# One transformer block with Macaron feed-forwards, windowed attention, pooling and embedding gate

A Trainium2 kernel in raw Bass, and a series of changes to it. Each change is traced through the code, then its result is given.

The kernel runs two feed-forward phases around a mixer phase of attention and pooling, then a gated embedding update, on two halves of 512 tokens. SP loads weight units through two raw buffers, the Pool engine splits them into high and low parts in numbered slots, and the tensor engine multiplies them into PSUM banks. ACT does squares, square roots, activations and copies, while the vector engine does reciprocals, products, splits and residual adds. In the mixer phase every engine but SP walks one list, PLAN, each doing its own part of a step, and counting semaphores order the parts. The sums of the norms, the query and key normalisations and the transposes of the values share `sum_bank`, whose order of use is the list BANK7.

## The inputs

The reference program's inputs, by name, type and shape:

~~~text
x: float32 [1, 1024, 1024]
p: float32 [1, 1, 1024, 256]
ffn1_norm: float32 [1, 1024]
ffn1_w_gu: float32 [1, 1024, 5632]
ffn1_w_down: float32 [1, 2816, 1024]
mix_norm: float32 [1, 1024]
w_in: float32 [1, 1024, 1280]
q_norm: float32 [1, 64]
k_norm: float32 [1, 64]
rel_bias: float32 [32, 8]
sinks: float32 [1, 8]
pool_w: float32 [1, 4, 128, 128]
pool_scale: float32 [1, 512]
w_out: float32 [1, 1024, 1024]
ffn2_norm: float32 [1, 1024]
ffn2_w_gu: float32 [1, 1024, 5632]
ffn2_w_down: float32 [1, 2816, 1024]
ple_norm: float32 [1, 1024]
ple_w_gate: float32 [1, 1024, 1024]
ple_b_gate: float32 [1, 1024]
ple_w_proj: float32 [1, 256, 1024]
ple_post_norm: float32 [1, 1024]
~~~

## The kernel

This version passes the check below. Parts that the changes do not touch are left out, as marked.

~~~python
import math
from contextlib import ExitStack
import numpy as np
import concourse.bass as bass
from concourse import mybir
F32 = mybir.dt.float32
F32R = mybir.dt.float32r
ACT = mybir.ActivationFunctionType
ALU = mybir.AluOpType
P = 128
D_MODEL = 1024
SEQ = 1024
N_Q_HEADS = 8
N_KV_HEADS = 2
HEAD_DIM = 64
ATTN_WIDTH = N_Q_HEADS * HEAD_DIM
KV_WIDTH = N_KV_HEADS * HEAD_DIM
N_BUCKETS = 32
MAX_DISTANCE = 128
WINDOW = 128
POOL_WINDOWS = (2, 4, 8, 16)
POOL_WIDTH = D_MODEL // 2
D_FF = 2816
PLE_DIM = 256
MACARON_WEIGHT = 0.5
EPS = 1e-6
NEG_INF = -1e30
KT = D_MODEL // P
PT_TILES = PLE_DIM // P
HALF = SEQ // 2
NB = SEQ // P
HB = NB // 2
HPK = N_Q_HEADS // N_KV_HEADS
NG = len(POOL_WINDOWS)
HALO = max(POOL_WINDOWS)
FT = D_FF // P
GF = 2
GROUPS = FT // GF
UNIT = KT * P
SKEW = 3 * P
C_G = {"ffn1": 0, "mix": 8, "ffn2": 16, "ple": 24, "post": 32}
C_BGATE, C_PSCALE, C_QN, C_KN, C_SINK, C_EPS, C_EPSQ = 40, 48, 52, 53, 54, 62, 63
N_SMALL = 64
C_GAIN = [C_G["ffn1"], C_G["mix"], C_G["ffn2"], C_G["ple"]]
K_ID, K_ONES, K_BLK, K_RC = 0, P, 2 * P, 3 * P
N_CONST = K_RC + NG * HALO
W_PROJ, W_FFN1 = 0, 2
FFN_UNITS = 3 * FT
W_IN = W_FFN1 + FFN_UNITS
N_IN = 10
W_OUT = W_IN + N_IN
W_FFN2 = W_OUT + KT
W_GATE = W_FFN2 + FFN_UNITS
N_UNITS = W_GATE + KT
NRAW = 2
N_MIXU = 2 * N_IN + 2 * KT
S_PROJ, S_POOLW = 0, 2
S_FFN1 = S_POOLW + 1
S_MIX = S_FFN1 + FFN_UNITS
S_FFN2 = S_MIX + N_MIXU
S_GATE = S_FFN2 + FFN_UNITS
EARLY = 3
LAG = 5
MIX_SLOTS = 2 * GF
DN_SLOT = 2 * GF
GU = 2 * FT
RES_FFN = 2 * KT * GROUPS
RES_MIX = 2 * KT
COL_Q, COL_K, COL_V, COL_U = 0, 4, 5, 6
POOLS = [(a, g) for a in (0, 1) for g in range(NG)]
def mix_plan():
    def win(a, what, i=0):
        return ("win", a, what, i)
    plan = [win(0, "k"), win(0, "v"), ("norm", 3), ("qks", 0, "k", 0), win(0, "q", 0), ("vt", 0)]
    def pooling(u):
        i = u // 2
        return [("pool", *POOLS[i])] + [("prep", *x) for x in POOLS[i + 1:i + 2]] if u % 2 == 0 else []
    order = [win(0, "q", t) for t in range(1, HPK)] + [win(0, "u", g) for g in range(NG)] + [win(1, "k")]
    tiles = [1] * HPK + [2] * HPK
    for j, step in enumerate(order):
        plan.append(step)
        if j < HPK:
            plan.append(("qks", 0, "q", j))
        plan += [("tile", 3, k) for k in range(sum(tiles[:j]), sum(tiles[:j + 1])) if k <= KT]
        if step == win(0, "u", 0):
            plan.append(("prep", 0, 0))
    fill = [win(1, "v")] + [win(1, "q", t) for t in range(HPK)] + [win(1, "u", g) for g in range(NG - 1)]
    ready = {0: [("qks", 1, "k", 0)], 1: [("vt", 1)], 2: [("qks", 1, "q", 0)], 3: [("qks", 1, "q", 1)],
             4: [("qks", 1, "q", 2)], 5: [("qks", 1, "q", 3)]}
    for u in range(NB):
        plan.append(("scores", u))
        plan += ready.get(u, [])
        plan.append(fill[u])
        plan += pooling(u)
        if u:
            plan.append(("pv", u - 1))
        plan.append(("probs", u))
    plan += [win(1, "u", NG - 1), ("pv", NB - 1)]
    for u in range(NB, 2 * NB):
        g = u - NB
        plan += [("scores", u), ("wout", 0, g)]
        plan += pooling(u)
        if u > NB:
            plan.append(("pv", u - 1))
        plan.append(("probs", u))
    plan += [("wouts",), ("pv", 2 * NB - 1), ("norm", 4)]
    for d in range(KT):
        plan.append(("wout", 1, d))
        if d:
            plan += [("tile", 4, k) for k in range(2 * d - 2, 2 * d) if k <= KT]
    return plan
PLAN = mix_plan()
WIN_ORDER = [[(s[2], s[3]) for s in PLAN if s[0] == "win" and s[1] == a] for a in (0, 1)]
assert all(len(x) == N_IN for x in WIN_ORDER)
def dram_unit(what, i):
    return W_IN + {"q": COL_Q, "k": COL_K, "v": COL_V, "u": COL_U}[what] + i
MAIN = [("proj", a, d) for a in (0, 1) for d in range(KT)]
MAIN += [s for s in PLAN if s[0] in ("win", "pool", "wout")]
MAIN += [("gate", a, d) for a in (0, 1) for d in range(KT)]
MAIN_AT = {s: n for n, s in enumerate(MAIN)}
MIXU = [s for s in PLAN if s[0] in ("win", "wout")]
MIXU_AT = {s: m for m, s in enumerate(MIXU)}
assert len(MIXU) == N_MIXU and N_MIXU % MIX_SLOTS == 0
N_GATE0 = MAIN_AT[("gate", 0, 0)]
def unit_of(step):
    return dram_unit(step[2], step[3]) if step[0] == "win" else W_OUT + step[2]
def freed_table():
    kinds = {"esq": 0, "act": 0, "lo": 0, "res": RES_FFN, "sig": 0}
    out = []
    for s in MAIN:
        if s[0] == "proj":
            k = "esq"
        elif s[0] == "win":
            k = "act"
        elif s[0] == "pool":
# ... lines 136 to 140 left out
        kinds[k] += 1
        out.append((k, kinds[k]))
    return out
FREED = freed_table()
BANK7 = [("norm", 0), ("norm", 1), ("e", 0), ("e", 1), ("norm", 2)]
BANK7 += [s for s in PLAN if s[0] in ("norm", "qks", "vt")] + [("norm", 5), ("norm", 6), ("norm", 7)]
BANK7_AT = {s: i for i, s in enumerate(BANK7)}
QKS = [s for s in PLAN if s[0] == "qks"]
QKS_AT = {s[1:]: i for i, s in enumerate(QKS)}
def program(nc, xT, pT, units, poolw, small, const, onehot, rel, band, e_dram, out):
    with ExitStack() as ctx:
# ... lines 152 to 162 left out
        for s in range(3 * GF):
            if s == DN_SLOT:
                dn_at = cursor[0]
            w_hi.append(place(f"w_hi{s}", (P, UNIT), F32R)[0])
            w_lo.append(place(f"w_lo{s}", (P, UNIT), F32R)[0])
        dn_end = cursor[0]
        raw = [place(f"raw{i}", (P, UNIT))[0] for i in range(NRAW)]
# ... lines 170 to 177 left out
        hn = [place(f"hn{i}", (P, HALF))[0] for i in range(2)]
        bias, bias_at = place("bias", (P, N_Q_HEADS, 2 * P))
        pw_hi, _ = place("pw_hi", (P, NG * P), F32R)
        pw_lo, _ = place("pw_lo", (P, NG * P), F32R)
# ... lines 182 to 196 left out
        UB = HALO + HALF
# ... lines 198 to 216 left out
        NEGM, SM, ES, DEN, RCP, MX = range(6)
        def col(c):
            return small_sb[:, c:c + 1]
        def tok(a):
            return slice(a * HALF, (a + 1) * HALF)
        def plain(ap):
            return ap.bitcast(F32)
        bank = [ctx.enter_context(nc.psum_tensor(f"bank{i}", [P, 512], F32)) for i in range(8)]
# ... lines 225 to 228 left out
        def sem(name):
            return ctx.enter_context(nc.semaphore(name))
# ... lines 231 to 266 left out
        def h_count(nrm, k):
            return KT * nrm + k + 1
        def sq_count(nrm, k):
            return KT * nrm + k + 1
        def acc_count(nrm, k):
            return (KT - 1) * nrm + k
# ... lines 273 to 278 left out
        def _(sp):
            def load(n, src, size=UNIT):
                if n >= NRAW:
                    sp.wait_ge(unit_split, n - NRAW + 1)
                sp.dma_start(raw[n % NRAW][:, 0:size], src).then_inc(raw_in[n % NRAW], 16)
            def ffn_loads(w0, s0, after):
                per = 3 * GF
                assert per % NRAW == 0
                for j in range(2 * GF):
                    load(s0 + j, units[w0 + j])
                with sp.Fori(0, GROUPS - 1) as g:
                    for j in range(per):
                        n = s0 + 2 * GF + j
                        sp.wait_ge(unit_split, g * per + (n - NRAW + 1))
                        src = units[bass.ds(g * per + (w0 + 2 * GF + j), 1), :, :].rearrange("a p n -> (a p) n")
                        sp.dma_start(raw[n % NRAW][:, :], src).then_inc(raw_in[n % NRAW], 16)
                for j in range(GF):
                    load(s0 + FFN_UNITS - GF + j, units[w0 + FFN_UNITS - GF + j])
                for j in range(2 * GF):
                    load(s0 + FFN_UNITS + j, units[after[j]])
            sp.dma_start(p_raw[:, :, :], pT.rearrange("(k p) t -> p k t", p=P)).then_inc(p_in, 16)
            for j in range(2):
                load(S_PROJ + j, units[W_PROJ + j])
            for h in range(N_Q_HEADS):
                sp.wait_ge(band_copied, h + 1)
                sp.dma_start(band[h], gband[h][:, :]).then_inc(band_out, 16)
            load(S_POOLW, poolw, NG * P)
            ffn_loads(W_FFN1, S_FFN1, [unit_of(s) for s in MIXU[:MIX_SLOTS]])
            for m in range(MIX_SLOTS, N_MIXU):
                load(S_MIX + m, units[unit_of(MIXU[m])])
            for i in range(4):
                sp.wait_ge(e_out[i], 16 * (2 * KT // 4))
            for a in (0, 1):
                sp.wait_ge(re_out[a], 16)
            sp.wait_ge(pv_made, 2 * NB)
            sp.wait_ge(pool_split, 2 * NG)
            sp.wait_ge(qk_normed, len(QKS))
            sp.wait_ge(scores_biased, HPK * 2 * NB)
            sp.dma_start(e_sb[0][:, :, :], e_dram[0, :, 0:KT, :]).then_inc(e_in[0], 16)
            for a in (0, 1):
                sp.dma_start(re_sb[:, a, :], e_dram[a, :, KT, :]).then_inc(e_in[a], 16)
            ffn_loads(W_FFN2, S_FFN2, [W_GATE + j for j in range(MIX_SLOTS)])
            sp.wait_ge(down_made, 2 * RES_FFN)
            sp.dma_start(e_sb[1][:, :, :], e_dram[1, :, 0:KT, :]).then_inc(e_in[1], 16)
            for m in range(MIX_SLOTS, 2 * KT):
                load(S_GATE + m, units[W_GATE + m % KT])
                if m >= MIX_SLOTS + 4:
                    store(sp, m - MIX_SLOTS - 4)
            for n in range(2 * KT - MIX_SLOTS - 4, 2 * KT):
                store(sp, n)
            sp.wait_ge(y_out, 16 * 2 * KT)
        @block.gpsimd
        def _(pool):
# ... lines 332 to 335 left out
            def unit(n, hi, lo, size=UNIT):
                pool.wait_ge(raw_in[n % NRAW], 16 * (n // NRAW + 1))
                split(raw[n % NRAW][:, 0:size], hi, lo, n + 1)
            def slot_unit(n, s):
                unit(n, w_hi[s][:, :], w_lo[s][:, :])
# ... lines 341 to 345 left out
            def pool_input(a, g):
                u, w, i = ub[:, g, :], POOL_WINDOWS[g], POOLS.index((a, g))
                if i:
                    pool.wait_ge(pool_in, i)
                pool.wait_ge(main_copied, copied(("win", a, "u", g)))
                s, t, reach = u, win_a[:, :], 1
                while reach < w:
# ... lines 353 to 367 left out
            def ffn_units(ph, s0):
# ... lines 369 to 373 left out
                            s, used, count = DN_SLOT + j, gate_made, g * (2 * GF) + (ph * GU + 1)
                        else:
                            s = j - GF
                            used, count = up_made, g * (2 * GF) + (ph * GU + GF + s // 2 + 1)
                        pool.wait_ge(used, count)
                        pool.wait_ge(raw_in[n % NRAW], g * (16 * per // NRAW) + 16 * (n // NRAW + 1))
                        pool.tensor_tensor(tick[:, :], zero[:, :], zero[:, :], ALU.add)
                        split(raw[n % NRAW][:, :], w_hi[s][:, :], w_lo[s][:, :], g * per + (n + 1))
                pool.wait_ge(gate_made, (ph + 1) * GU - 2 * GF + 1)
                for j in range(GF):
                    slot_unit(s0 + FFN_UNITS - GF + j, DN_SLOT + j)
                for s in range(MIX_SLOTS):
                    if s == 2:
                        a = acc[1][:, :]
                        for k in range(1, KT):
                            pool.wait_ge(square_made, sq_count(4 * ph + 3, k))
                            if k >= 2:
                                pool.wait_ge(squares_added, acc_count(4 * ph + 3, k - 1))
                            pool.tensor_tensor(a, a, sq[k % 2][:, :], ALU.add).then_inc(squares_added, 1)
                    pool.wait_ge(up_made, (ph + 1) * GU - GF + s // 2 + 1)
                    slot_unit(s0 + FFN_UNITS + s, s)
            pool.memset(zero[:, :], 0.0).then_inc(zero_made, 1)
            pool.wait_ge(zero_made, 1)
            for j in range(2):
                slot_unit(S_PROJ + j, DN_SLOT + j)
# ... lines 399 to 407 left out
            ffn_units(0, S_FFN1)
            pool.wait_ge(down_made, RES_FFN)
            link(pool.memset(ub[:, :, 0:HALO], 0.0))
            for step in PLAN:
                if step[0] in ("win", "wout"):
                    m = MIXU_AT[step] + MIX_SLOTS
                    pool.wait_ge(main_made, MAIN_AT[step] + 1)
# ... lines 415 to 424 left out
        def _(pe):
# ... lines 426 to 429 left out
            def wait_sum_bank(use):
                i = BANK7_AT[use]
                if i:
                    kind, *which = BANK7[i - 1]
                    done = {"e": e_std, "norm": std_made, "qks": qk_std, "vt": v_copied}[kind]
                    pe.wait_ge(done, (QKS_AT[tuple(which)] if kind == "qks" else which[0]) + 1)
            def wait_main_bank(n):
                if n >= 2:
                    kind, value = FREED[n - 2]
                    pe.wait_ge(freed_sem[kind], value)
            def norm_sum(nrm):
                pe.wait_ge(squares_added, acc_count(nrm, KT - 1))
                wait_sum_bank(("norm", nrm))
                pe.matmul(sum_bank[:, :], ones, acc[nrm % 2][:, :], start=True, stop=True).then_inc(sum_made, 1)
            def e_sums(a):
                pe.wait_ge(e_added[a], KT - 1)
                wait_sum_bank(("e", a))
                pe.matmul(sum_bank[:, :], ones, eacc[a][:, :], start=True, stop=True).then_inc(e_sum, 1)
            def terms(ps, s, a, ks, nrm=None, start=True, stop=True):
                for k in ks:
                    if nrm is not None:
                        pe.wait_ge(h_split, h_count(nrm, k))
                    c = slice(k * P, (k + 1) * P)
                    last = three(ps[:, :], w_hi[s][:, c], w_lo[s][:, c], h_hi[:, k, tok(a)], h_lo[:, k, tok(a)],
                                 start and k == ks[0], stop and k == ks[-1])
                return last
            def eight(ps, s, a, nrm=None):
                return terms(ps, s, a, range(KT), nrm)
            def ffn(ph, s0):
                per = 3 * GF
                def gate(g, i, nrm=None):
                    a, f = i // GF, i % GF
                    if nrm is None:
                        pe.wait_ge(h_split, h_count(4 * ph + a, KT - 1))
                    if i >= 2:
                        pe.wait_ge(product_made, g * (2 * GF) + (ph * GU + i - 1))
                    pe.wait_ge(unit_split, g * per + (s0 + 2 * f + 1))
                    eight(gate_bank[i % 2], 2 * f, a, nrm).then_inc(gate_made, 1)
                def up(g, i):
                    a, f = i // GF, i % GF
                    pe.wait_ge(unit_split, g * per + (s0 + 2 * f + 2))
                    eight(up_bank[i % 2], 2 * f + 1, a).then_inc(up_made, 1)
                def gate_up(g, i, nrm=None):
                    gate(g, i, nrm)
                    up(g, i)
                def down_tiles(g, a, tiles, fs, banks=down_bank):
                    for d in tiles:
                        r = a * KT + d
                        if banks is last_bank:
                            used, ps = (r - len(banks) if d >= len(banks) else None), banks[d % len(banks)]
                        else:
                            used, ps = (r - len(banks) if r >= len(banks) else None), banks[r % len(banks)]
                        if used is not None and fs[0] == 0:
                            pe.wait_ge(res_added, g * (2 * KT) + (ph * (RES_FFN + RES_MIX) + used + 1))
                        c = slice(d * P, (d + 1) * P)
                        for f in fs:
                            last = three(ps[:, :], w_hi[DN_SLOT + f][:, c], w_lo[DN_SLOT + f][:, c],
                                         act_hi[:, f, tok(a)], act_lo[:, f, tok(a)], f == 0, f == GF - 1)
                        if fs[-1] == GF - 1:
                            last.then_inc(down_made, 1)
                def down(g, a):
                    pe.wait_ge(act_split, g * (2 * GF) + (ph * GU + GF * (a + 1)))
                    pe.wait_ge(unit_split, g * per + (s0 + per))
                    down_tiles(g, a, range(KT), range(GF))
                if ph == 0:
                    pe.wait_ge(band_copied, N_Q_HEADS)
                    pe.wait_ge(e_square, 2 * KT - 1)
                else:
                    pe.wait_ge(res_added, RES_FFN + RES_MIX - 1)
                gate_up(0, 0, nrm=4 * ph)
                norm_sum(4 * ph + 1)
                if ph == 0:
                    pe.wait_ge(e_square, 2 * KT)
                gate_up(0, 1)
                gate_up(0, 2, nrm=4 * ph + 1)
                if ph == 0:
                    e_sums(0)
                gate_up(0, 3)
# ... lines 508 to 521 left out
                up(g, 2)
                norm_sum(4 * ph + 2)
                gate_up(g, 3)
                assert GF == 2
# ... lines 526 to 529 left out
                down_tiles(g, 1, range(4, KT), range(GF), last_bank)
            pe.wait_ge(oh_in, 16)
            pe.wait_ge(const_in, 16)
            for h in range(N_Q_HEADS):
                pe.wait_ge(rel_spread, h + 1)
                if h >= len(band_bank):
                    pe.wait_ge(band_copied, h - len(band_bank) + 1)
                pe.matmul(band_bank[h % len(band_bank)][:, 0:SKEW], relb[:, h, :], oh_sb[:, :], start=True, stop=True).then_inc(band_made, 1)
            pe.wait_ge(p_split, PT_TILES)
            for a in (0, 1):
                for d in range(KT):
# ... lines 541 to 549 left out
                    if n == 1:
                        norm_sum(0)
            ffn(0, S_FFN1)
            def pv(u):
                b = u // 2
                pe.wait_ge(probsT_copied, u + 1)
                pe.wait_ge(v_copied, b // HB + 1)
                if u:
                    pe.wait_ge(attn_split, u)
                kbs = (1,) if b == 0 else (0, 1)
                for kb in kbs:
                    last = pe.matmul(pv_bank[:, :], v_sb[:, b - 1 + kb, :], probsT[:, kb, :],
                                     start=kb == kbs[0], stop=kb == 1)
                last.then_inc(pv_made, 1)
            pe.wait_ge(product_made, GU)
            seen = set()
            for step in PLAN:
                kind = step[0]
                if kind == "win":
                    n, m, a = MAIN_AT[step], MIXU_AT[step], step[1]
                    if n >= 2 * KT + 2:
                        wait_main_bank(n)
                    pe.wait_ge(unit_split, S_MIX + m + 1)
                    eight(main_bank[n % 2], m % MIX_SLOTS, a, None if a in seen else 2 + a).then_inc(main_made, 1)
                    seen.add(a)
                elif kind == "norm":
                    if step[1] == 3:
                        norm_sum(3)
                elif kind == "qks":
                    i = QKS_AT[step[1:]]
                    pe.wait_ge(qk_square, i + 1)
                    wait_sum_bank(step)
                    pe.matmul(sum_bank[:, :], blockones, qb[i % 2][:, :], start=True, stop=True).then_inc(qk_sum, 1)
                elif kind == "vt":
                    pe.wait_ge(main_copied, copied(("win", step[1], "v", 0)))
                    wait_sum_bank(step)
                    for j in range(HB):
                        c = slice(j * P, (j + 1) * P)
                        last = pe.transpose(sum_bank[:, c], vT[:, c], ident)
                    last.then_inc(v_turned, 1)
                elif kind == "scores":
                    u = step[1]
                    b, kv = u // 2, u % 2
                    p0, off = kv * HEAD_DIM, (P if b == 0 else 0)
                    if u == 0:
                        pe.wait_ge(res_added, RES_FFN)
                    pe.wait_ge(qk_normed, QKS_AT[(b // HB, "q", HPK - 1)] + 1)
                    if u:
                        pe.wait_ge(scores_biased, HPK * u)
                    for h in range(HPK):
                        c = (h % 2) * 2 * P
                        last = pe.matmul(score_bank[h // 2][:, c + off:c + 2 * P],
                                         q_sb[p0:p0 + HEAD_DIM, h, b * P:(b + 1) * P],
                                         k_sb[p0:p0 + HEAD_DIM, max(b - 1, 0) * P:(b + 1) * P], start=True, stop=True)
                    last.then_inc(scores_made, 1)
                elif kind == "probs":
                    u = step[1]
                    pe.wait_ge(probs_normed, HPK * (u + 1))
                    if u:
                        pe.wait_ge(probsT_copied, u)
                    for kb in ((1,) if u < 2 else (0, 1)):
                        for h in range(HPK):
                            last = pe.transpose(probsT_bank[kb][:, h * P:(h + 1) * P],
                                                probs[:, h, kb * P:(kb + 1) * P], ident)
                    last.then_inc(probs_turned, 1)
                elif kind == "pv":
                    if step[1] < 2 * NB - 1:
                        pv(step[1])
                elif kind == "pool":
                    n, g = MAIN_AT[step], step[2]
                    wait_main_bank(n)
                    pe.wait_ge(pool_in, POOLS.index(step[1:]) + 1)
                    c = slice(g * P, (g + 1) * P)
                    three(main_bank[n % 2][:, :], pw_hi[:, c], pw_lo[:, c], d_hi[:, :], d_lo[:, :],
                          True, True).then_inc(main_made, 1)
                elif kind == "wouts":
                    pe.wait_ge(pool_split, NG * 2)
                    for d in (0, 1):
                        wout = ("wout", 1, d)
                        n, m = MAIN_AT[wout], MIXU_AT[wout]
                        wait_main_bank(n)
                        pe.wait_ge(unit_split, S_MIX + m + 1)
                        terms(main_bank[n % 2], m % MIX_SLOTS, 1, range(HPK, KT), stop=False)
                        if d == 0:
                            pv(2 * NB - 1)
                            norm_sum(4)
                elif kind == "wout":
                    n, m, a = MAIN_AT[step], MIXU_AT[step], step[1]
                    pe.wait_ge(attn_split, NB * (a + 1))
                    if a and step[2] < 2:
                        terms(main_bank[n % 2], m % MIX_SLOTS, a, range(HPK), start=False).then_inc(main_made, 1)
                        continue
                    wait_main_bank(n)
                    pe.wait_ge(unit_split, S_MIX + m + 1)
                    pe.wait_ge(pool_split, NG * (a + 1))
                    eight(main_bank[n % 2], m % MIX_SLOTS, a).then_inc(main_made, 1)
            ffn(1, S_FFN2)
            pe.wait_ge(product_made, 2 * GU)
            for a in (0, 1):
                for d in range(KT):
                    n, m = MAIN_AT[("gate", a, d)], a * KT + d
                    if m >= 2:
                        wait_main_bank(n)
                    pe.wait_ge(unit_split, S_GATE + m + 1)
                    eight(main_bank[n % 2], m % MIX_SLOTS, a, 6 + a if d == 0 else None).then_inc(main_made, 1)
                    if m == 1:
                        norm_sum(7)
        @block.scalar
        def _(act):
            def square(nrm, k, src):
                dst = acc[nrm % 2] if k == 0 else sq[k % 2]
                if k == 0:
                    if nrm >= 2:
                        act.wait_ge(sum_made, nrm - 1)
                elif k <= 2:
                    if nrm >= 1:
                        act.wait_ge(squares_added, acc_count(nrm, 0))
                else:
                    act.wait_ge(squares_added, acc_count(nrm, k - 2))
                act.activation(dst[:, :], src, ACT.Square).then_inc(square_made, 1)
            def std(nrm):
                act.wait_ge(sum_made, nrm + 1)
                if nrm >= 2:
                    act.wait_ge(h_normed, h_count(nrm - 2, KT - 1))
                act.activation(rstd[nrm % 2][:, :], sum_bank[:, :], ACT.Sqrt, bias=col(C_EPS),
                               scale=1.0 / D_MODEL).then_inc(std_made, 1)
            def round_h(nrm, k):
                act.wait_ge(h_normed, h_count(nrm, k))
                act.activation(h_hi[:, k, tok(nrm % 2)], hn[k % 2][:, :], ACT.Copy).then_inc(h_rounded, 1)
            def ffn(ph):
                def silu_tile(g, i):
                    act.wait_ge(gate_made, g * (2 * GF) + (ph * GU + i + 1))
                    act.activation(silu[i % 2][:, :], gate_bank[i % 2][:, :], ACT.Silu).then_inc(silu_made, 1)
                def round_tile(g, i):
                    act.wait_ge(product_made, g * (2 * GF) + (ph * GU + i + 1))
                    act.activation(act_hi[:, i % GF, tok(i // GF)], prod[i % 2][:, :], ACT.Copy).then_inc(act_rounded, 1)
                if ph == 0:
                    for k in range(KT):
                        act.wait_ge(x_in[2 + k // (KT // 2)], 16)
                        square(1, k, x_sb[:, k, tok(1)])
                    for i in range(4):
                        act.wait_ge(e_out[i], 16 * (2 * KT // 4))
                silu_tile(0, 0)
                std(4 * ph + 1)
                if ph == 0:
                    act.wait_ge(band_out, 16 * N_Q_HEADS)
                round_tile(0, 0)
                for k in range(KT):
                    round_h(4 * ph + 1, k)
                for i in (1, 2):
                    silu_tile(0, i)
                    round_tile(0, i)
                if ph == 0:
                    e_root(0)
                silu_tile(0, 3)
                round_tile(0, 3)
                if ph == 0:
                    e_root(1)
                    act.wait_ge(e_added[0], KT - 1)
                    act.wait_ge(e_added[1], KT - 1)
                    skewed = bass.AP(tensor=band.tensor, offset=P - 1, ap=[[SKEW - 1, P], [P * SKEW, N_Q_HEADS], [1, 2 * P]])
                    act.dma_start(bias[:, :, :], skewed).then_inc(bias_in, 16)
                    for a in (0, 1):
                        act.wait_ge(e_rstd, a + 1)
                        act.dma_start(e_dram[a, :, KT, :], eacc[a][:, :]).then_inc(re_out[a], 16)
                with act.Fori(1, GROUPS - 1) as g:
                    for i in range(2 * GF):
                        silu_tile(g, i)
                        round_tile(g, i)
                g = GROUPS - 1
                r0 = ph * (RES_FFN + RES_MIX) + 2 * KT * g
                for i in range(2):
                    silu_tile(g, i)
                    round_tile(g, i)
                silu_tile(g, 2)
                for k in range(KT):
                    act.wait_ge(res_added, r0 + k + 1)
                    square(4 * ph + 2, k, x_sb[:, k, tok(0)])
                round_tile(g, 2)
                std(4 * ph + 2)
                for k in range(EARLY):
                    round_h(4 * ph + 2, k)
                silu_tile(g, 3)
                round_tile(g, 3)
                for k in range(KT):
                    if EARLY + k < KT:
                        round_h(4 * ph + 2, EARLY + k)
                    act.wait_ge(res_added, r0 + KT + k + 1)
                    square(4 * ph + 3, k, x_sb[:, k, tok(1)])
            act.dma_start(const_sb[:, :], const).then_inc(const_in, 16)
            act.dma_start(small_sb[:, :], small).then_inc(small_in, 16)
            act.dma_start(oh_sb[:, :], onehot).then_inc(oh_in, 16)
            act.dma_start(rel_sb[0:N_BUCKETS, :], rel).then_inc(rel_in, 16)
            for i in range(4):
                a, k = i // 2, (i % 2) * (KT // 2)
                act.dma_start(x_sb[:, k:k + KT // 2, tok(a)],
                              xT[k * P:(k + KT // 2) * P, tok(a)].rearrange("(k p) t -> p k t", p=P)).then_inc(x_in[i], 16)
            for h in range(N_Q_HEADS):
                act.wait_ge(band_made, h + 1)
                act.activation(gband[h][:, :], band_bank[h % 4][:, 0:SKEW], ACT.Copy).then_inc(band_copied, 1)
                act.wait_ge(x_in[h // (KT // 2)], 16)
                square(0, h, x_sb[:, h, tok(0)])
            def e_root(a):
                act.wait_ge(e_sum, a + 1)
                act.activation(eacc[a][:, :], sum_bank[:, :], ACT.Sqrt, bias=col(C_EPS), scale=1.0 / D_MODEL).then_inc(e_std, 1)
# ... lines 755 to 780 left out
            for step in PLAN:
                kind = step[0]
                if kind == "win":
                    n, a, what, i = MAIN_AT[step], *step[1:]
                    ps = main_bank[n % 2][:, :]
# ... lines 786 to 794 left out
                    else:
# ... lines 796 to 801 left out
                        act.activation(qb[j % 2][:, :], dst, ACT.Square).then_inc(qk_square, 1)
                elif kind == "qks":
                    i, q = QKS_AT[step[1:]], step[2] == "q"
                    act.wait_ge(qk_sum, i + 1)
                    act.activation(qb[i % 2][:, :], sum_bank[:, :], ACT.Sqrt, bias=col(C_EPSQ if q else C_EPS),
                                   scale=1.0 if q else 1.0 / HEAD_DIM).then_inc(qk_std, 1)
                elif kind == "vt":
                    a = step[1]
                    act.wait_ge(v_turned, a + 1)
                    act.activation(v_sb[:, a * HB:(a + 1) * HB, :], sum_bank[:, :].rearrange("p (b c) -> p b c", b=HB),
                                   ACT.Copy).then_inc(v_copied, 1)
                elif kind == "norm":
                    std(step[1])
                elif kind == "tile":
# ... lines 816 to 846 left out
                elif kind == "wout":
                    a, d = step[1:]
                    act.wait_ge(res_added, RES_FFN + a * KT + d + 1)
                    square(4 + a, d, x_sb[:, d, tok(a)])
            ffn(1)
            for a in (0, 1):
                for d in range(KT):
                    n, m = MAIN_AT[("gate", a, d)], a * KT + d
                    act.wait_ge(main_made, n + 1)
                    if m >= 2:
                        act.wait_ge(y_made, m - 1)
                    act.activation(silu[m % 2][:, :], main_bank[n % 2][:, :], ACT.Sigmoid,
                                   bias=col(C_BGATE + d)).then_inc(sig_made, 1)
                    if m == 1:
                        std(7)
                    for k in range(max(0, 2 * m - 2), min(2 * m, KT)):
                        round_h(7, k)
        @block.vector
        def _(dve):
            steps = [0]
            def link(ins):
                steps[0] += 1
                ins.then_inc(dve_step, 1)
                dve.wait_ge(dve_step, steps[0])
            def accumulate(nrm, k):
                dve.wait_ge(square_made, sq_count(nrm, k))
                if k >= 2:
                    dve.wait_ge(squares_added, acc_count(nrm, k - 1))
                a = acc[nrm % 2][:, :]
                dve.tensor_tensor(a, a, sq[k % 2][:, :], ALU.add).then_inc(squares_added, 1)
            def reciprocal(nrm):
                r = rstd[nrm % 2][:, :]
                dve.wait_ge(std_made, nrm + 1)
                dve.reciprocal(r, r).then_inc(rstd_made, 1)
                dve.wait_ge(rstd_made, nrm + 1)
# ... lines 882 to 891 left out
            def tile(nrm, k):
                if k < KT:
                    norm_tile(nrm, k)
                if k:
                    split_tile(nrm, k - 1)
            def e_reciprocal(a):
                dve.wait_ge(e_std, a + 1)
                dve.reciprocal(eacc[a][:, :], eacc[a][:, :]).then_inc(e_rstd, 1)
            def ffn(ph):
                def product(g, i):
                    t = ph * GU + i + 1
                    dve.wait_ge(up_made, g * (2 * GF) + t)
                    dve.wait_ge(silu_made, g * (2 * GF) + t)
                    if i >= 2:
                        dve.wait_ge(act_split, g * (2 * GF) + t - 2)
                    dve.tensor_tensor(prod[i % 2][:, :], silu[i % 2][:, :], up_bank[i % 2][:, :], ALU.mult).then_inc(product_made, 1)
                    dve.wait_ge(act_rounded, g * (2 * GF) + t)
                    f, a = i % GF, tok(i // GF)
                    dve.tensor_tensor(act_lo[:, f, a], prod[i % 2][:, :], plain(act_hi[:, f, a]), ALU.subtract).then_inc(act_split, 1)
                def residual(g, r, ps=None):
                    ps = ps or down_bank[r % 3]
                    dve.wait_ge(down_made, g * (2 * KT) + (ph * RES_FFN + r + 1))
                    x = x_sb[:, r % KT, tok(r // KT)]
                    dve.scalar_tensor_tensor(x, ps[:, :], MACARON_WEIGHT, x, ALU.mult, ALU.add).then_inc(res_added, 1)
                for k in range(1 if ph == 0 else KT - 1, KT):
                    accumulate(4 * ph + 1, k)
                product(0, 0)
                reciprocal(4 * ph + 1)
                for k in range(KT + 1):
                    tile(4 * ph + 1, k)
                for i in (1, 2):
                    product(0, i)
                if ph == 0:
                    e_reciprocal(0)
                product(0, 3)
                for r in range(2 * KT):
                    residual(0, r)
                if ph == 0:
                    e_reciprocal(1)
                with dve.Fori(1, GROUPS - 1) as g:
                    for i in range(2 * GF):
                        product(g, i)
                    for r in range(2 * KT):
                        residual(g, r)
                g, na = GROUPS - 1, 4 * ph + 2
                for i in range(2):
                    product(g, i)
                for k in range(KT):
                    residual(g, k)
                    if k >= 2:
                        accumulate(na, k - 1)
                accumulate(na, KT - 1)
                product(g, 2)
                reciprocal(na)
                for k in range(EARLY):
                    tile(na, k)
                product(g, 3)
                for k in range(KT):
                    residual(g, KT + k, last_bank[k % len(last_bank)])
                    if EARLY + k <= KT:
                        tile(na, EARLY + k)
# ... lines 953 to 955 left out
            dve.wait_ge(const_in, 16)
            for h in range(N_Q_HEADS):
                dve.tensor_scalar(relb[:, h, :], const_sb[0:N_BUCKETS + 1, K_ONES:K_ONES + P], rel_sb[:, h:h + 1], None,
                                  ALU.mult).then_inc(rel_spread, 1)
            dve.wait_ge(p_in, 16)
            for k in range(PT_TILES):
# ... lines 962 to 983 left out
            for step in PLAN:
                kind = step[0]
                if kind == "norm":
                    nrm = step[1]
                    if nrm > 3:
                        accumulate(nrm, KT - 1)
                    reciprocal(nrm)
                elif kind == "tile":
                    tile(*step[1:])
                elif kind == "qks":
                    a, what, i = step[1:]
                    j = QKS_AT[step[1:]]
# ... lines 996 to 1000 left out
                elif kind == "scores":
# ... lines 1002 to 1004 left out
                    for h in range(HPK):
                        c = (h % 2) * 2 * P
                        hh = kv * HPK + h
                        dve.tensor_tensor_reduce(probs[:, h, off:], score_bank[h // 2][:, c + off:c + 2 * P],
                                                 bias[:, hh, off:], 1.0, col(C_SINK + hh), ALU.add, ALU.max,
                                                 stats[:, MX, h:h + 1]).then_inc(scores_biased, 1)
                    dve.wait_ge(scores_biased, HPK * (u + 1))
# ... lines 1012 to 1032 left out
                elif kind == "wout":
                    n, a, d = MAIN_AT[step], *step[1:]
                    if d == 0:
                        dve.wait_ge(res_added, RES_FFN + a * KT)
                    dve.wait_ge(main_made, n + 1)
                    x = x_sb[:, d, tok(a)]
                    dve.tensor_tensor(x, x, main_bank[n % 2][:, :], ALU.add).then_inc(res_added, 1)
                    if d >= 2:
                        accumulate(4 + a, d - 1)
            ffn(1)
            def finish(m):
                a, d = m // KT, m % KT
                e = e_sb[a][:, d, :]
                x = x_sb[:, d, tok(a)]
                dve.wait_ge(e_in[a], 32)
                link(dve.scalar_tensor_tensor(e, e, col(C_G["post"] + d), re_sb[:, a, :], ALU.mult, ALU.mult))
                dve.wait_ge(sig_made, m + 1)
                link(dve.tensor_tensor(e, e, silu[m % 2][:, :], ALU.mult))
                dve.tensor_tensor(x, x, e, ALU.add).then_inc(y_made, 1)
            for m in range(2 * KT):
                finish(m)
                if m == 1:
                    reciprocal(7)
                for k in range(max(0, 2 * m - 2), min(2 * m, KT + 1)):
                    tile(7, k)
def build(nc, xT, pT, units, poolw, small, const, onehot, rel, out):
    band = nc.dram_tensor("band", (N_Q_HEADS, P, SKEW), F32, kind="Internal").ap()
    e_dram = nc.dram_tensor("e_dram", (2, P, KT + 1, HALF), F32, kind="Internal").ap()
    program(nc, xT, pT, units, poolw, small, const, onehot, rel, band, e_dram, out)
def constants():
    c = np.zeros((P, N_CONST), np.float32)
    c[:, K_ID:K_ID + P] = np.eye(P)
    c[:, K_ONES:K_ONES + P] = 1.0
    c[:, K_BLK:K_BLK + P] = np.kron(np.eye(P // HEAD_DIM), np.ones((HEAD_DIM, HEAD_DIM)))
    for g, w in enumerate(POOL_WINDOWS):
        c[:, K_RC + g * HALO:K_RC + (g + 1) * HALO] = 1.0 / np.minimum(np.arange(HALO) + 1, w)
    return c
def onehots():
    oh = np.zeros((N_BUCKETS + 1, SKEW), np.float32)
    half = N_BUCKETS // 2
    for i in range(SKEW):
        n = 2 * P - 1 - i
        if 0 <= n < WINDOW:
            b = n if n < half else min(N_BUCKETS - 1, half + int(
                math.log(n / half) / math.log(MAX_DISTANCE / half) * (N_BUCKETS - half) + 1e-9))
            oh[b, i] = 1.0
# ... lines 1079 to 1085 left out
def pack_square(w):
    n = w.shape[1] // P
    return w.reshape(KT, P, n, P).transpose(2, 1, 0, 3).reshape(n, P, UNIT)
def kernel(x, p, ffn1_norm, ffn1_w_gu, ffn1_w_down, mix_norm, w_in, q_norm, k_norm,
# ... lines 1090 to 1103 left out
    def by_partition(v):
        return np.asarray(v)[0].reshape(-1, P).T
    def twice(v):
        return np.tile(np.asarray(v)[0], P // HEAD_DIM)[:, None]
    eps = np.zeros((P, 2), np.float32)
    eps[:, 0], eps[:, 1] = EPS, EPS * HEAD_DIM
    small = np.concatenate([
        by_partition(ffn1_norm), by_partition(mix_norm), by_partition(ffn2_norm), by_partition(ple_norm),
        by_partition(ple_post_norm), by_partition(ple_b_gate), by_partition(pool_scale), twice(q_norm), twice(k_norm),
        np.broadcast_to(np.asarray(sinks), (P, N_Q_HEADS)), eps], axis=1)
    arrays = {
        "xT": f(np.asarray(x)[0].T), "pT": f(np.asarray(p)[0, 0].T), "units": f(units),
# ... lines 1116 to 1119 left out
    args = [nc.dram_tensor(f"in_{k}", v.shape, mybir.dt.from_np(v.dtype), kind="ExternalInput").ap()
            for k, v in arrays.items()]
    out = nc.dram_tensor("outT", (D_MODEL, SEQ), F32, kind="ExternalOutput").ap()
# ... lines 1123 to 1126 left out
~~~

## The check

Each version is built for the chip and then run in the instruction-level simulator with its race detector on. The run must end, and the outputs must be finite and agree with the reference within bounds. A version can fail by a data race (a PSUM bank conflict among them), a semaphore race, a deadlock, NaN or inf, wrong values, a read of memory that it has not written, or a refusal by the build. The simulator fills memory that was never written with NaN and refuses most reads of bytes that still belong to an earlier tile.

## Change 1, to the kernel above

~~~diff
--- before.py
+++ after.py
@@ -71,16 +71,18 @@
 def mix_plan():
     def win(a, what, i=0):
         return ("win", a, what, i)
-    plan = [win(0, "k"), win(0, "v"), ("norm", 3), ("qks", 0, "k", 0), win(0, "q", 0), ("vt", 0)]
+    plan = [win(0, "k"), win(0, "v"), ("qks", 0, "k", 0), win(0, "q", 0), ("vt", 0)]
     def pooling(u):
         i = u // 2
         return [("pool", *POOLS[i])] + [("prep", *x) for x in POOLS[i + 1:i + 2]] if u % 2 == 0 else []
     order = [win(0, "q", t) for t in range(1, HPK)] + [win(0, "u", g) for g in range(NG)] + [win(1, "k")]
-    tiles = [1] * HPK + [2] * HPK
+    tiles = [0, 1, 1, 1, 2, 2, 2, 0]
     for j, step in enumerate(order):
         plan.append(step)
-        if j < HPK:
-            plan.append(("qks", 0, "q", j))
+        if j == 0:
+            plan.append(("norm", 3))
+        elif j <= HPK:
+            plan.append(("qks", 0, "q", j - 1))
         plan += [("tile", 3, k) for k in range(sum(tiles[:j]), sum(tiles[:j + 1])) if k <= KT]
         if step == win(0, "u", 0):
             plan.append(("prep", 0, 0))
@@ -383,7 +385,7 @@
                 for j in range(GF):
                     slot_unit(s0 + FFN_UNITS - GF + j, DN_SLOT + j)
                 for s in range(MIX_SLOTS):
-                    if s == 2:
+                    if s == 3:
                         a = acc[1][:, :]
                         for k in range(1, KT):
                             pool.wait_ge(square_made, sq_count(4 * ph + 3, k))
@@ -632,7 +634,7 @@
                         terms(main_bank[n % 2], m % MIX_SLOTS, 1, range(HPK, KT), stop=False)
                         if d == 0:
                             pv(2 * NB - 1)
-                            norm_sum(4)
+                    norm_sum(4)
                 elif kind == "wout":
                     n, m, a = MAIN_AT[step], MIXU_AT[step], step[1]
                     pe.wait_ge(attn_split, NB * (a + 1))
@@ -652,7 +654,7 @@
                         wait_main_bank(n)
                     pe.wait_ge(unit_split, S_GATE + m + 1)
                     eight(main_bank[n % 2], m % MIX_SLOTS, a, 6 + a if d == 0 else None).then_inc(main_made, 1)
-                    if m == 1:
+                    if m == 2:
                         norm_sum(7)
         @block.scalar
         def _(act):
@@ -857,9 +859,9 @@
                         act.wait_ge(y_made, m - 1)
                     act.activation(silu[m % 2][:, :], main_bank[n % 2][:, :], ACT.Sigmoid,
                                    bias=col(C_BGATE + d)).then_inc(sig_made, 1)
-                    if m == 1:
+                    if m == 2:
                         std(7)
-                    for k in range(max(0, 2 * m - 2), min(2 * m, KT)):
+                    for k in range(max(0, 2 * m - 4), min(2 * m - 2, KT)):
                         round_h(7, k)
         @block.vector
         def _(dve):
@@ -1051,9 +1053,9 @@
                 dve.tensor_tensor(x, x, e, ALU.add).then_inc(y_made, 1)
             for m in range(2 * KT):
                 finish(m)
-                if m == 1:
+                if m == 2:
                     reciprocal(7)
-                for k in range(max(0, 2 * m - 2), min(2 * m, KT + 1)):
+                for k in range(max(0, 2 * m - 4), min(2 * m - 2, KT + 1)):
                     tile(7, k)
 def build(nc, xT, pT, units, poolw, small, const, onehot, rel, out):
     band = nc.dram_tensor("band", (N_Q_HEADS, P, SKEW), F32, kind="Internal").ap()
~~~

It moves ("norm", 3), the query qks steps of half 0 and most of the tile steps later in PLAN, and delays norm 3's Pool adds, norm_sum(4) and the norm 7 work. Two things are to be checked: whether each qb buffer is finished with by its qks step before a later win squares into it, and whether norm 7's tiles are split before half 1's gate matmuls need h_split.

ACT ends a query's win step with `act.activation(qb[j % 2][:, :], dst, ACT.Square)`, where the index comes from QKS_AT: key 0, then queries 0, 1, 2 as 1, 2, 3. Query 2 therefore squares into qb[1], the buffer of query 0. The changed loop appends ("qks", 0, "q", 0) only after win(0, "q", 2).

ACT walks PLAN in order, so query 0's Sqrt, which also writes qb[1] and alone raises qk_std to 2, stands behind query 2's square. Held until query 0 is finished with qb[1], that square waits for an instruction behind it in ACT's own stream; unheld, it would be overwritten by that Sqrt. No order of waits serves both. The kernel above passes, and a wait in the lines left out of ACT's win step likely holds ACT there. With ACT held, qk_std stays 1, query 0 is never normalised, and PE's `wait_sum_bank` for query 1 needs qk_std >= 2, so everything stops.

Norm 7 is in order: DVE issues tiles 0 to 8 at m = 2 to 6, ACT rounds at m = 2 to 5, and half 1's gate waits for h_split 57 to 64 only at m = 8.

Verdict: it deadlocks.

Result: the version deadlocked.

~~~text
DeadlockException: Deadlock detected!
simulate(): machine quiescent with 25 timeline(s) still parked — deadlock:
  core 0 I-240: parked on SemWait { wait: SyncWait { sync_type: semaphore, id: 111, ant_name: Some("unit_split"), wait_mode: sem_ge_imm, wait_value: Some(80), wait_reg: None }, receive_overhead_ns: 0 }
  core 0 I-2505: parked on DeviceAcquire { device: Engine { engine: PE, component: WAIT_STAGE }, role: OTHER, parts: DeviceParts { mask: 65535, mode: 0 } }
  core 0 I-2505: parked on SemWait { wait: SyncWait { sync_type: semaphore, id: 158, ant_name: Some("qk_std"), wait_mode: sem_ge_imm, wait_value: Some(2), wait_reg: None }, receive_overhead_ns: 29 }
  core 0 I-2507: parked on DeviceAcquire { device: Engine { engine: PE, component: WAIT_STAGE }, role: OTHER, parts: DeviceParts { mask: 65535, mode: 0 } }
[cut]
~~~

## Change 2, to the kernel above

~~~diff
--- before.py
+++ after.py
@@ -71,16 +71,18 @@
 def mix_plan():
     def win(a, what, i=0):
         return ("win", a, what, i)
-    plan = [win(0, "k"), win(0, "v"), ("norm", 3), ("qks", 0, "k", 0), win(0, "q", 0), ("vt", 0)]
+    plan = [win(0, "k"), win(0, "v"), ("qks", 0, "k", 0), win(0, "q", 0), ("norm", 3)]
     def pooling(u):
         i = u // 2
         return [("pool", *POOLS[i])] + [("prep", *x) for x in POOLS[i + 1:i + 2]] if u % 2 == 0 else []
     order = [win(0, "q", t) for t in range(1, HPK)] + [win(0, "u", g) for g in range(NG)] + [win(1, "k")]
-    tiles = [1] * HPK + [2] * HPK
+    tiles = [0, 1, 1, 1, 2, 2, 2, 0]
     for j, step in enumerate(order):
         plan.append(step)
-        if j < HPK:
-            plan.append(("qks", 0, "q", j))
+        if j == 0:
+            plan.append(("norm", 3))
+        elif j <= HPK:
+            plan.append(("qks", 0, "q", j - 1))
         plan += [("tile", 3, k) for k in range(sum(tiles[:j]), sum(tiles[:j + 1])) if k <= KT]
         if step == win(0, "u", 0):
             plan.append(("prep", 0, 0))
@@ -383,7 +385,7 @@
                 for j in range(GF):
                     slot_unit(s0 + FFN_UNITS - GF + j, DN_SLOT + j)
                 for s in range(MIX_SLOTS):
-                    if s == 2:
+                    if s == 3:
                         a = acc[1][:, :]
                         for k in range(1, KT):
                             pool.wait_ge(square_made, sq_count(4 * ph + 3, k))
@@ -632,7 +634,7 @@
                         terms(main_bank[n % 2], m % MIX_SLOTS, 1, range(HPK, KT), stop=False)
                         if d == 0:
                             pv(2 * NB - 1)
-                            norm_sum(4)
+                    norm_sum(4)
                 elif kind == "wout":
                     n, m, a = MAIN_AT[step], MIXU_AT[step], step[1]
                     pe.wait_ge(attn_split, NB * (a + 1))
@@ -652,7 +654,7 @@
                         wait_main_bank(n)
                     pe.wait_ge(unit_split, S_GATE + m + 1)
                     eight(main_bank[n % 2], m % MIX_SLOTS, a, 6 + a if d == 0 else None).then_inc(main_made, 1)
-                    if m == 1:
+                    if m == 2:
                         norm_sum(7)
         @block.scalar
         def _(act):
@@ -857,9 +859,9 @@
                         act.wait_ge(y_made, m - 1)
                     act.activation(silu[m % 2][:, :], main_bank[n % 2][:, :], ACT.Sigmoid,
                                    bias=col(C_BGATE + d)).then_inc(sig_made, 1)
-                    if m == 1:
+                    if m == 2:
                         std(7)
-                    for k in range(max(0, 2 * m - 2), min(2 * m, KT)):
+                    for k in range(max(0, 2 * m - 4), min(2 * m - 2, KT)):
                         round_h(7, k)
         @block.vector
         def _(dve):
@@ -1051,9 +1053,9 @@
                 dve.tensor_tensor(x, x, e, ALU.add).then_inc(y_made, 1)
             for m in range(2 * KT):
                 finish(m)
-                if m == 1:
+                if m == 2:
                     reciprocal(7)
-                for k in range(max(0, 2 * m - 2), min(2 * m, KT + 1)):
+                for k in range(max(0, 2 * m - 4), min(2 * m - 2, KT + 1)):
                     tile(7, k)
 def build(nc, xT, pT, units, poolw, small, const, onehot, rel, out):
     band = nc.dram_tensor("band", (N_Q_HEADS, P, SKEW), F32, kind="Internal").ap()
~~~

It lists ("norm", 3) at two points of PLAN, takes ("vt", 0) out, shifts query qks and tile steps, and delays norm 3's Pool adds, norm_sum(4) and norm 7. Two things are to be checked: whether wait_sum_bank(("norm", 3)) waits only on a count reachable before that sum, and whether v_turned and v_copied reach the counts that vt and pv wait for.

`BANK7_AT = {s: i for i, s in enumerate(BANK7)}` keeps the last index of a repeated key. Behind five fixed entries and ("qks", 0, "k", 0) at 5, BANK7 now holds ("norm", 3) at 6 and at 7, so BANK7_AT gives 7. `wait_sum_bank` takes entry 6 as the previous user, which is ("norm", 3) itself, and asks for std_made >= 4.

The three earlier norms leave sum_made and std_made at 3. PE's first norm_sum(3) would make sum_made 4 but waits for std_made 4. ACT's std(3) would make std_made 4 but first executes `act.wait_ge(sum_made, nrm + 1)`, which is 4. DVE's reciprocal(3) needs std_made 4 as well, so neither count moves.

With ("vt", 0) gone, only ("vt", 1) raises v_turned, to 1, while ACT's vt step for a = 1 waits for 2, and v_copied stays 0 against the 1 that pv(0) needs. Query 0's qks also stands behind win(0, "q", 2), which reuses qb[1]. Both further faults lie later in PLAN than the first ("norm", 3), which PE never passes.

Verdict: it deadlocks.

Result: the version deadlocked.

~~~text
DeadlockException: Deadlock detected!
simulate(): machine quiescent with 10 timeline(s) still parked — deadlock:
  Core 0: ACT waits for PE, PE waits for ACT.
  The program has branches, so an instruction said to be still to come may never run.
  Core 0: ACT is stuck at I-5554 (EventSemaphore, just before kernel.py:676): sum_made (Sem150) is 3 and must be >= 4. PE I-2415 (Matmult, kernel.py:445) would add 1, but PE is stuck at it; 5 more instructions would add to it.
  Core 0: PE is stuck at I-2415 (Matmult, kernel.py:445): std_made (Sem151) is 3 and must be >= 4. ACT I-5555 (Activation, kernel.py:676) would add 1, but comes 1 instruction after I-5554, where ACT is stuck; 5 more instructions would add to it.
[cut]
~~~

## Change 3, to the kernel above

~~~diff
--- before.py
+++ after.py
@@ -455,6 +455,13 @@
                 return last
             def eight(ps, s, a, nrm=None):
                 return terms(ps, s, a, range(KT), nrm)
+            def bands():
+                pe.wait_ge(oh_in, 16)
+                pe.wait_ge(rel_spread, N_Q_HEADS)
+                for h in range(N_Q_HEADS):
+                    if h >= 3:
+                        pe.wait_ge(band_copied, h - 2)
+                    pe.matmul(band_bank[h % 3][:, 0:SKEW], relb[:, h, :], oh_sb[:, :], start=True, stop=True).then_inc(band_made, 1)
             def ffn(ph, s0):
                 per = 3 * GF
                 def gate(g, i, nrm=None):
@@ -492,7 +499,6 @@
                     pe.wait_ge(unit_split, g * per + (s0 + per))
                     down_tiles(g, a, range(KT), range(GF))
                 if ph == 0:
-                    pe.wait_ge(band_copied, N_Q_HEADS)
                     pe.wait_ge(e_square, 2 * KT - 1)
                 else:
                     pe.wait_ge(res_added, RES_FFN + RES_MIX - 1)
~~~

It defines a function bands() without adding a call, keeps the inline band loop, and removes the tensor engine's wait for band_copied at the start of ffn(0). Two things are to be checked: whether ACT's last band_bank read is ordered before ffn(0) writes any shared bank, and whether the inline loop alone brings band_made to exactly the counts that ACT waits for.

Each pass of ACT's band loop copies `band_bank[h % 4]` and then issues `square(0, h, x_sb[:, h, tok(0)])`. The eighth square thus stands behind the eighth copy, and the Trainium skill's page "PSUM — Partial Sum Buffer" states that ScalarE's queue is strict FIFO. An add by `accumulate(nrm, k)` first waits for `sq_count(nrm, k)` squares, which is 8 for norm 0 and k = 7.

PE calls norm_sum(0) in the projection loop, ahead of `ffn(0, S_FFN1)`, and that sum waits for squares_added >= acc_count(0, 7) = 7. The same page says that matmuls start in program order. Every matmul of ffn(0) therefore starts after the eighth square, and so after the last band read; the removed wait only repeated this order.

The inline loop issues eight matmuls, each with `.then_inc(band_made, 1)`, and ACT waits for 1 to 8 in turn. Before reusing a bank, PE waits for `h - len(band_bank) + 1` copies, which includes the copy that emptied it. No line calls bands(), so it issues nothing and band_made ends at exactly 8.

Verdict: it passes the check.

Result: the version passed the check.

## Change 4, to the kernel above

~~~diff
--- before.py
+++ after.py
@@ -71,16 +71,15 @@
 def mix_plan():
     def win(a, what, i=0):
         return ("win", a, what, i)
-    plan = [win(0, "k"), win(0, "v"), ("norm", 3), ("qks", 0, "k", 0), win(0, "q", 0), ("vt", 0)]
+    plan = [win(0, "k"), win(0, "v"), ("qks", 0, "k", 0), win(0, "q", 0), ("norm", 3)]
     def pooling(u):
         i = u // 2
         return [("pool", *POOLS[i])] + [("prep", *x) for x in POOLS[i + 1:i + 2]] if u % 2 == 0 else []
     order = [win(0, "q", t) for t in range(1, HPK)] + [win(0, "u", g) for g in range(NG)] + [win(1, "k")]
-    tiles = [1] * HPK + [2] * HPK
+    tiles = [0, 1, 1, 1, 2, 2, 2, 0]
     for j, step in enumerate(order):
         plan.append(step)
-        if j < HPK:
-            plan.append(("qks", 0, "q", j))
+        plan += [("qks", 0, "q", j)] if j < HPK else [("vt", 0)] if j == HPK else []
         plan += [("tile", 3, k) for k in range(sum(tiles[:j]), sum(tiles[:j + 1])) if k <= KT]
         if step == win(0, "u", 0):
             plan.append(("prep", 0, 0))
@@ -383,7 +382,7 @@
                 for j in range(GF):
                     slot_unit(s0 + FFN_UNITS - GF + j, DN_SLOT + j)
                 for s in range(MIX_SLOTS):
-                    if s == 2:
+                    if s == 3:
                         a = acc[1][:, :]
                         for k in range(1, KT):
                             pool.wait_ge(square_made, sq_count(4 * ph + 3, k))
@@ -632,7 +631,7 @@
                         terms(main_bank[n % 2], m % MIX_SLOTS, 1, range(HPK, KT), stop=False)
                         if d == 0:
                             pv(2 * NB - 1)
-                            norm_sum(4)
+                    norm_sum(4)
                 elif kind == "wout":
                     n, m, a = MAIN_AT[step], MIXU_AT[step], step[1]
                     pe.wait_ge(attn_split, NB * (a + 1))
@@ -652,7 +651,7 @@
                         wait_main_bank(n)
                     pe.wait_ge(unit_split, S_GATE + m + 1)
                     eight(main_bank[n % 2], m % MIX_SLOTS, a, 6 + a if d == 0 else None).then_inc(main_made, 1)
-                    if m == 1:
+                    if m == 2:
                         norm_sum(7)
         @block.scalar
         def _(act):
@@ -857,9 +856,9 @@
                         act.wait_ge(y_made, m - 1)
                     act.activation(silu[m % 2][:, :], main_bank[n % 2][:, :], ACT.Sigmoid,
                                    bias=col(C_BGATE + d)).then_inc(sig_made, 1)
-                    if m == 1:
+                    if m == 2:
                         std(7)
-                    for k in range(max(0, 2 * m - 2), min(2 * m, KT)):
+                    for k in range(max(0, 2 * m - 4), min(2 * m - 2, KT)):
                         round_h(7, k)
         @block.vector
         def _(dve):
@@ -1051,9 +1050,9 @@
                 dve.tensor_tensor(x, x, e, ALU.add).then_inc(y_made, 1)
             for m in range(2 * KT):
                 finish(m)
-                if m == 1:
+                if m == 2:
                     reciprocal(7)
-                for k in range(max(0, 2 * m - 2), min(2 * m, KT + 1)):
+                for k in range(max(0, 2 * m - 4), min(2 * m - 2, KT + 1)):
                     tile(7, k)
 def build(nc, xT, pT, units, poolw, small, const, onehot, rel, out):
     band = nc.dram_tensor("band", (N_Q_HEADS, P, SKEW), F32, kind="Internal").ap()
~~~

It moves ("norm", 3), ("vt", 0) and most of the tile steps later in PLAN, and delays norm 3's Pool adds, norm_sum(4) and the norm 7 work. Two things are to be checked: whether norm 3's adds at slot 3 can finish without waiting on work behind norm_sum(3), and whether the reordered sum_bank uses, with vt after win(0, "u", 1), keep one order on all engines.

Pool reaches the adds at `if s == 3:` after splitting mixer units 0, 1 and 2, whose waits are up_made 43, 43 and 44, all raised within ffn(0). The adds wait for square_made 26 to 32 from ACT's ffn(0), whose squares need residuals of ffn(0). On PE the steps before norm_sum(3) are win "k", "v" and "q" 0 and key 0's qks, and their weights are just units 0, 1 and 2. Unit 3 is split after the adds and first used by win(0, "q", 1), behind the sum. No add waits on work behind norm_sum(3).

BANK7 is built from PLAN, and each key occurs once. From key 0 on, PE's uses are key 0, norm 3, queries 0 to 3, vt 0. Their waits are std_made 3, qk_std 1, std_made 4, then qk_std 2, 3, 4 and 5. ACT drains the bank in the same PLAN order, so each count comes from a read already ahead in its stream. The next use, ("qks", 1, "k", 0), waits for v_copied 1, which vt 0 gives; pv(0) needs the same 1. In qb, each query's qks still precedes the win two queries later. norm_sum(4) moves only behind the d = 1 terms, whose waits are met by wout(0, 7) and earlier steps, and norm 7's tiles end at m = 6, before half 1's gate at m = 8.

Verdict: it passes the check.

Result: the version passed the check.
